# A change to a kernel

A Trainium2 kernel in Tile for eight cores. Each change is traced through the code before it is run; then its result is given, and at the end why.

## The reference

~~~python
import math
import jax, jax.numpy as jnp
from jax import lax
import numpy as np
D_MODEL = 1024
BATCH = 1
SEQ = 512
DEPTH = 1
D_A = 512
HEAD_DIM_A = 128
N_HEADS_A = D_A // HEAD_DIM_A
CHUNK_A = 64
N_HEADS_B = 8
HEAD_DIM_B = 64
D_B = N_HEADS_B * HEAD_DIM_B
IDX_HEADS = 8
IDX_DIM = 64
TOPK_MAX = 256
Q_BLOCK = 128
N_BUCKETS = 32
MAX_DISTANCE = 128
ALPHA = (2 * DEPTH) ** 0.25
BETA = (8 * DEPTH) ** -0.25
LN_EPS = 1e-5
RMS_EPS = 1e-6
SPLITS = [D_A, D_A, D_A, D_A, D_B, D_B, D_B, D_B, IDX_HEADS * IDX_DIM, IDX_DIM, IDX_HEADS, D_MODEL, D_MODEL]
N_IN = sum(SPLITS)
kernel_name = "hgrn2_dsa_gated_hybrid_deepnorm"
def layer_norm(x, g, b):
    xf = x.astype(jnp.float32)
    mu = jnp.mean(xf, axis=-1, keepdims=True)
    var = jnp.mean(jnp.square(xf - mu), axis=-1, keepdims=True)
    return ((xf - mu) * lax.rsqrt(var + LN_EPS) * g.astype(jnp.float32) + b.astype(jnp.float32)).astype(x.dtype)
def t5_bucket(dist):
    max_exact = N_BUCKETS // 2
    d = jnp.maximum(dist, 0)
    df = jnp.maximum(d, 1).astype(jnp.float32)
    large = max_exact + (jnp.log(df / max_exact) / math.log(MAX_DISTANCE / max_exact)
                         * (N_BUCKETS - max_exact)).astype(jnp.int32)
    large = jnp.minimum(large, N_BUCKETS - 1)
    return jnp.where(d < max_exact, d, large)
def hgrn2_mix(q, f_logit, i, lb):
    B, L, _ = q.shape
    nc = L // CHUNK_A
    f32 = jnp.float32
    fl = f_logit.astype(f32)
    lbf = lb.astype(f32)
    log_f = jnp.logaddexp(jnp.log(lbf), jnp.log1p(-lbf) + jax.nn.log_sigmoid(fl))
    k = (1.0 - lbf) * jax.nn.sigmoid(-fl)
    def heads(t):
        return t.astype(f32).reshape(B, nc, CHUNK_A, N_HEADS_A, HEAD_DIM_A).transpose(1, 0, 3, 2, 4)
    qh, kh, vh, gh = heads(q), heads(k), heads(i), heads(log_f)
    bcum = jnp.cumsum(gh, axis=-2)
    causal = jnp.tril(jnp.ones((CHUNK_A, CHUNK_A), dtype=bool))[:, :, None]
    def step(S, inp):
        qc, kc, vc, bc = inp
        o_inter = jnp.einsum('bhtk,bhkv->bhtv', qc * jnp.exp(bc), S)
        diff = bc[:, :, :, None, :] - bc[:, :, None, :, :]
        decay = jnp.where(causal, jnp.exp(jnp.where(causal, diff, 0.0)), 0.0)
        scores = jnp.einsum('bhtk,bhtsk,bhsk->bhts', qc, decay, kc)
        o = o_inter + jnp.einsum('bhts,bhsv->bhtv', scores, vc)
        b_last = bc[:, :, -1:, :]
        S = jnp.exp(b_last[:, :, 0, :, None]) * S + jnp.einsum('bhsk,bhsv->bhkv', kc * jnp.exp(b_last - bc), vc)
        return S, o
    S0 = jnp.zeros((B, N_HEADS_A, HEAD_DIM_A, HEAD_DIM_A), f32)
    _, o = lax.scan(step, S0, (qh, kh, vh, bcum))
    return o.transpose(1, 0, 3, 2, 4).reshape(B, L, N_HEADS_A, HEAD_DIM_A)
def dsa_mix(q, k, v, q_idx, k_idx, w_idx, rel_bias):
    B, L, _ = q.shape
    f32 = jnp.float32
    topk = min(TOPK_MAX, L // 4)
    nb = L // Q_BLOCK
    kh = k.reshape(B, L, N_HEADS_B, HEAD_DIM_B)
    vh = v.reshape(B, L, N_HEADS_B, HEAD_DIM_B)
    kif = k_idx.astype(f32)
    key_pos = jnp.arange(L, dtype=jnp.int32)
    bidx = jnp.arange(B)[:, None, None]
    def to_blocks(t):
        return t.reshape(B, nb, Q_BLOCK, t.shape[-1]).transpose(1, 0, 2, 3)
    def block(args):
        qb, qib, wb, start = args
        qpos = start + jnp.arange(Q_BLOCK, dtype=jnp.int32)
        causal = key_pos[None, :] <= qpos[:, None]
        qi = qib.astype(f32).reshape(B, Q_BLOCK, IDX_HEADS, IDX_DIM)
        dots = jnp.einsum('bthd,bsd->bths', qi, kif) * (IDX_DIM ** -0.5)
        score = jnp.einsum('bth,bths->bts', wb.astype(f32) * (IDX_HEADS ** -0.5), jax.nn.relu(dots))
        score = jnp.where(causal[None], score, -jnp.inf)
        _, idx = lax.top_k(score, topk)
        valid = idx <= qpos[None, :, None]
        ks = kh[bidx, idx]
        vs = vh[bidx, idx]
        qh = qb.reshape(B, Q_BLOCK, N_HEADS_B, HEAD_DIM_B)
        logits = jnp.einsum('bthd,btkhd->bhtk', qh, ks).astype(f32) * (HEAD_DIM_B ** -0.5)
        bias = rel_bias[t5_bucket(qpos[None, :, None] - idx)].astype(f32)
        logits = logits + bias.transpose(0, 3, 1, 2)
        logits = jnp.where(valid[:, None], logits, -jnp.inf)
        p = jax.nn.softmax(logits, axis=-1)
        o = jnp.einsum('bhtk,btkhd->bthd', p.astype(vs.dtype), vs)
        return o.reshape(B, Q_BLOCK, D_B)
    starts = jnp.arange(nb, dtype=jnp.int32) * Q_BLOCK
    o = lax.map(block, (to_blocks(q), to_blocks(q_idx), to_blocks(w_idx), starts))
    return o.transpose(1, 0, 2, 3).reshape(B, L, D_B)
def hybrid_layer(x, w_in, b_in, w_up_a, w_up_b, w_out, lb, norm_a_g, rel_bias, ln_g, ln_b):
    B, L, _ = x.shape
    proj = jnp.einsum('bld,dn->bln', x, w_in) + b_in
    cuts = [int(c) for c in np.cumsum(SPLITS)[:-1]]
    qa, fa, ia, za, qb, kb, vb, zb, qi, ki, wi, ga, gb = jnp.split(proj, cuts, axis=-1)
    oa = hgrn2_mix(qa, fa, ia, lb)
    oa = oa * lax.rsqrt(jnp.mean(jnp.square(oa), axis=-1, keepdims=True) + RMS_EPS)
    oa = oa.reshape(B, L, D_A) * norm_a_g.astype(jnp.float32)
    ua = jnp.einsum('blc,cd->bld', (oa.astype(x.dtype) * jax.nn.silu(za)), w_up_a)
    ob = dsa_mix(qb, kb, vb, qi, ki, wi, rel_bias)
    ub = jnp.einsum('blc,cd->bld', ob * jax.nn.silu(zb), w_up_b)
    merged = jax.nn.sigmoid(ga) * ua + jax.nn.sigmoid(gb) * ub
    y = jnp.einsum('bld,de->ble', merged, w_out)
    return layer_norm(ALPHA * x + y, ln_g, ln_b)
def setup_float32(seed: int = 0) -> dict:
    key = jax.random.key(0)
    ks = jax.random.split(key, 12)
    f32 = jnp.float32
    x = jax.random.normal(ks[0], (BATCH, SEQ, D_MODEL), f32)
    w_in = jax.random.normal(ks[1], (DEPTH, D_MODEL, N_IN), f32) * D_MODEL ** -0.5
    b_in = jax.random.normal(ks[2], (DEPTH, N_IN), f32) * 0.02
    w_up_a = jax.random.normal(ks[3], (DEPTH, D_A, D_MODEL), f32) * (D_A ** -0.5) * BETA
    w_up_b = jax.random.normal(ks[4], (DEPTH, D_B, D_MODEL), f32) * (D_B ** -0.5) * BETA
    w_out = jax.random.normal(ks[5], (DEPTH, D_MODEL, D_MODEL), f32) * (D_MODEL ** -0.5) * BETA
    lb_logits = jax.random.normal(ks[6], (DEPTH, D_A), f32) * 0.5
    norm_a_g = 1.0 + 0.02 * jax.random.normal(ks[7], (DEPTH, D_A), f32)
    rel_bias = jax.random.normal(ks[8], (N_BUCKETS, N_HEADS_B), f32) * 0.5
    ln_g = 1.0 + 0.02 * jax.random.normal(ks[9], (DEPTH, D_MODEL), f32)
    ln_b = 0.02 * jax.random.normal(ks[10], (DEPTH, D_MODEL), f32)
    return {"x": x, "w_in": w_in, "b_in": b_in, "w_up_a": w_up_a, "w_up_b": w_up_b, "w_out": w_out,
            "lb_logits": lb_logits, "norm_a_g": norm_a_g, "rel_bias": rel_bias, "ln_g": ln_g, "ln_b": ln_b}
def reference_float32(x, w_in, b_in, w_up_a, w_up_b, w_out, lb_logits, norm_a_g, rel_bias, ln_g, ln_b):
    lbs = jnp.cumsum(jax.nn.softmax(lb_logits.astype(jnp.float32), axis=0), axis=0)
    lbs = lbs - lbs[0:1]
    h = x
    for layer in range(DEPTH):
        h = hybrid_layer(h, w_in[layer], b_in[layer], w_up_a[layer], w_up_b[layer], w_out[layer],
                         lbs[layer], norm_a_g[layer], rel_bias, ln_g[layer], ln_b[layer])
    return h
_drawn_inputs = setup_float32
def setup_float32(seed=0):
    import zlib
    import numpy as np
    out = dict(_drawn_inputs(seed))
    spreads = {}
    factors = {'b_in': 8.0,
     'w_up_b': 2.876,
     'norm_a_g': 8.0,
     'rel_bias': 8.0,
     'ln_g': 2.845,
     'ln_b': 2.92}
    for name, (base, spread) in spreads.items():
        noise = np.random.default_rng([zlib.crc32(name.encode()), seed]).standard_normal(out[name].shape)
        drawn = base * np.exp(spread * noise) if base else spread * noise
        out[name] = __import__('jax').numpy.asarray(drawn.astype(out[name].dtype))
    for name, factor in factors.items():
        out[name] = (out[name] * factor).astype(out[name].dtype)
    return out
def setup_inputs():
    return {k: jnp.asarray(v).astype(jnp.bfloat16) for k, v in setup_float32(0).items()}
def reference(**inputs):
    out = reference_float32(**{k: v.astype(jnp.float32) for k, v in inputs.items()})
    return jax.tree.map(lambda v: v.astype(jnp.bfloat16), out)
~~~

## The kernel

This version passes the check below. Parts that the changes do not touch are left out, as marked.

~~~python
import math
import numpy as np
import ml_dtypes
import concourse.bass as bass
from concourse import mybir
BF = mybir.dt.bfloat16
F32 = mybir.dt.float32
A = mybir.AluOpType
AF = mybir.ActivationFunctionType
AX = mybir.AxisListType
GROUPS = [list(range(8))]
ALPHA = 2.0 ** 0.25
BIG = -1e30
NEG = -3e38
def input_shard_spec():
    return {}
def _bucket(d):
    d = np.maximum(d, 0)
    df = np.maximum(d, 1).astype(np.float32)
    large = 16 + (np.log(df / np.float32(16)) / np.float32(math.log(128 / 16)) * np.float32(16)).astype(np.int32)
    large = np.minimum(large, 31)
    return np.where(d < 16, d, large)
def _consts():
    bf = ml_dtypes.bfloat16
    t = np.arange(128)
    lev = np.zeros((128, 9, 128), np.float32)
    msk = np.zeros((128, 8, 128), np.float32)
    for L in range(7):
        H = 64 >> L
        B = 2 * H
        mid = (t // B) * B + H
        for c in range(128):
            if c >= mid[c]:
                lev[(t >= mid[c]) & (t <= c), L, c] = 1
            else:
                lev[(t >= c) & (t < mid[c]), L, c] = 1
        msk[:, L, :] = ((t[:, None] // B) == (t[None, :] // B)) & (t[:, None] < mid[:, None]) & (t[None, :] >= mid[None, :])
    lev[:, 7, :] = t[:, None] <= t[None, :]
    lev[:, 8, :] = t[:, None] >= t[None, :]
    msk[:, 7, :] = t[:, None] == t[None, :]
    ident = np.eye(128, dtype=np.float32)
    oh = np.zeros((32, 1024), np.float32)
    bk = _bucket(511 - np.arange(1024))
    oh[bk, np.arange(1024)] = 1
    cm = np.zeros((8, 128, 256), np.float32)
    for r in range(8):
        p = np.arange(128)
        half, hf, i = p // 64, (p % 64) // 32, p % 32
        pos = 256 * hf + 32 * r + i
        s = 256 * half[:, None] + np.arange(256)[None, :]
        cm[r] = np.where(s <= pos[:, None], 0.0, BIG)
    flag = np.zeros((8, 128, 1), np.float32)
    flag[1::2] = 1.0
    pair = ((t % 64)[:, None] == (t % 64)[None, :]).astype(np.float32) / 1024.0
    return dict(lev=lev.reshape(128, 1152).astype(bf), msk=msk.reshape(128, 1024).astype(bf), ident=ident.astype(bf),
                oh=oh.astype(bf), cm=cm.astype(bf), flag=flag, pair=pair)
def kernel(tc, ins, outs):
    nc = tc.nc
    out = outs[0]
    C = _consts()
    D = {k: nc.inline_tensor(np.ascontiguousarray(v), name="c_" + k) for k, v in C.items()}
    vhd = nc.vector.partition_id() % 2
    gpid = nc.gpsimd.partition_id()
    w_in = ins["w_in"][0].rearrange("(a p) n -> p a n", p=128)
    b_in = ins["b_in"]
    x = ins["x"][0]
    dma = nc.sync.dma_start
    pe, act, dve, pool = nc.tensor, nc.scalar, nc.vector, nc.gpsimd
# ... lines 69 to 76 stand in the diff
            return sb.tile(shape, dt, name=name)
        def PM(name, shape=(128, 512), dt=F32):
            return pm.tile(list(shape), dt, name=name, tag="pm")
# ... lines 80 to 89 stand in the diff
        dma(out=ident, in_=D["ident"][:, :])
        dma(out=wki[:], in_=w_in[:, :, 4608:4680])
        dma(out=bqi[0:1, :], in_=b_in[:, 4096:4680])
        spid = nc.scalar.partition_id()
# ... lines 94 to 99 stand in the diff
        jd = pid // 2
        act.preload_act_table_set("natural_log_exp_and_others")
        cm = T("cm", [128, 256])
# ... lines 103 to 117 stand in the diff
                dma(out=relb[:], in_=ins["rel_bias"][:, :])
                dma(out=oh[:], in_=D["oh"][:, :])
# ... lines 120 to 132 stand in the diff
        lev = T("lev", [128, 1152])
        wgt = T("wgt", [128, 8, 256])
        relb = T("relb", [32, 8])
# ... lines 136 to 142 stand in the diff
        wub = T("wub", [128, 4, 1024])
        wo = T("wo", [128, 8, 1024])
        upa = ins["w_up_a"][0].rearrange("(a p) d -> p a d", p=128)
        upb = ins["w_up_b"][0].rearrange("(a p) d -> p a d", p=128)
        wov = ins["w_out"][0].rearrange("(a p) d -> p a d", p=128)
        def late_load(tile, src, a, hold):
            act.copy(tile[0:1, a, 0:1], hold)
            dma(out=tile[:, a:a + 2, :], in_=src[:, a:a + 2, :])
        o1 = T("o1", [128, 512])
# ... lines 152 to 162 stand in the diff
        pool.memset(qsc[0:64, :], 0.125)
        pool.memset(qsc[64:128, :], 1.0)
        epr = T("epr", [128, 2], F32)
        pool.memset(epr[:, 0:1], 1e-6)
        pool.memset(epr[:, 1:2], 4e-5)
        lst = T("lst", [128, 129], F32)
        pool.memset(lst[:, 0:1], 3e38)
        pa = T("pa", [128, 2, 64])
        pb = T("pb", [128, 2, 64])
        for e in range(2):
            pool.tensor_copy(pa[:, e, :], ident[:, 0:64])
            pool.tensor_copy(pb[:, e, :], ident[:, 64:128])
        i2 = T("i2", [128, 64])
        pool.tensor_tensor(i2[:], ident[:, 0:64], ident[:, 64:128], A.add)
        nid = T("nid", [128, 128])
        pool.tensor_scalar(nid[:], ident, -1.0, None, A.mult)
        prv = T("prv", [128, 128])
        pool.tensor_copy(prv[:].rearrange("p (a i) -> p a i", i=32), ident.rearrange("p (a i) -> p a i", i=32)[:, :, ::-1])
        qz = T("qz", [128, 2, 8, 64])
# ... lines 182 to 191 stand in the diff
            pe.transpose(tp[:, k, :], xmy[:, k * 128:(k + 1) * 128], ident)
        xTm = T("xTm", [128, 8, 64])
        xo = xTm[:].rearrange("p (c k) m -> p k c m", c=2)
        xi = tp[:].rearrange("p k (c m) -> p k c m", c=2)
        dve.tensor_copy(xo[:, 0:2], xi[:, 0:2])
        act.copy(xo[:, 2:4], xi[:, 2:4])
        wki2 = T("wki2", [128, 8, 2, 64])
        bki2 = T("bki2", [128, 2, 64])
        for d in range(2):
            dve.tensor_copy(wki2[:, :, d, :], wki[:, :, 0:64])
            dve.tensor_copy(bki2[:, d, :], bqi[:, 512:576])
        ps = PM("ps", (128, 64))
        for k in range(8):
            pe.matmul(ps[:], lhsT=wki2[:, k].rearrange("p a b -> p (a b)"), rhs=xTm[:, k, :], start=(k == 0), stop=False)
# ... lines 206 to 212 stand in the diff
            inc = cc.remote_dma_broadcast_einops(kia[:], kim[:], remote_sem=cc.sems[0], repeat="R p f -> S p R f")
            cc.wait_inc(cc.sems[0], inc, acquire=[kia[:]])
        with tc.collective(replica_groups=GROUPS, shared_outs=[xTa[:]], sems=1, stream="xT") as cc:
            inc = cc.remote_dma_broadcast_einops(xTa[:], xTm[:].rearrange("p k m -> p (k m)"), remote_sem=cc.sems[0], repeat="R p f -> S p R f")
            cc.wait_inc(cc.sems[0], inc, acquire=[xTa[:]])
        xt5 = xTa[:].rearrange("p r (k h i) -> p r k h i", k=8, h=2)
        def x_nat(k):
            return xt5[:, :, k, :, :].rearrange("p r h i -> p h r i")
        def x_rank(k):
            return xTa[:].rearrange("p r (k m) -> p r k m", k=8)[:, :, k, :]
        ps = PM("ps", (128, 4, 64))
        for c in range(4):
            for k in range(8):
                pe.matmul(ps[:, c, :], lhsT=wqi[:, k, c * 128:c * 128 + 128], rhs=xTm[:, k, :], start=(k == 0), stop=False)
            pe.matmul(ps[:, c, :], lhsT=bqi[:, c * 128:c * 128 + 128], rhs=o1[:, 0:64], start=False, stop=True)
        dve.tensor_copy(qib[0:64, :, 0:64], ps[0:64, :, :])
        act.copy(qib[64:128, :, 64:128], ps[64:128, :, :])
# ... lines 230 to 236 stand in the diff
        dve.tensor_copy(wsel[64:128, :], psv[:, :, 1])
# ... lines 238 to 244 stand in the diff
        for c in range(4):
# ... lines 246 to 252 stand in the diff
        for h in range(2):
# ... lines 254 to 266 stand in the diff
            m8 = lst[:, 1 + 8 * i:9 + 8 * i]
            dve.max(m8, cur[:])
            if i < 15:
                dve.match_replace(wk[:], m8, cur[:], NEG)
            cur = wk
        lb = T("lb", [64, 129], F32)
        dve.tensor_copy(lb[:], lst[64:128, :])
        cand = T("cand", [64, 129], F32)
        dve.tensor_tensor(cand[:], lst[0:64, :], lb[:, ::-1], A.min)
        red = T("red", [64, 1], F32)
        dve.tensor_reduce(red[:], cand[:], AX.X, A.max)
        thr = T("thr", [128, 1], F32)
# ... lines 279 to 285 stand in the diff
        hi = T("hi", [128, 2, 128])
# ... lines 287 to 303 stand in the diff
        dve.tensor_tensor(flo[:], fps, fhi[:], A.subtract)
        kv = T("kv", [128, 512])
# ... lines 306 to 320 stand in the diff
            cc.wait_inc(cc.sems[0], inc, acquire=[kva[:]])
        rev = T("rev", [8, 1024])
        for h in range(2):
            ps = PM("ps", (8, 512))
            pe.matmul(ps[:], lhsT=relb[:], rhs=oh[:, h * 512:h * 512 + 512], start=True, stop=True)
            act.copy(rev[:, h * 512:h * 512 + 512], ps[:])
        dtab = dr.tile([8, 1024], BF, name="dtab")
        dma(out=dtab[:, :], in_=rev[:])
        for hp in range(2):
            for hf in range(2):
                off = (7 - pid) * 32 + (511 - 256 * hf - 224 - 31)
                n = 256 * (hf + 1)
                v = dtab[hp:hp + 1, bass.ds(off, n)]
                src = bass.AP(v.tensor, v.offset, [[1, 32], [2048, 4], [1, n]])
                dma(out=bias[hp * 64 + hf * 32:hp * 64 + hf * 32 + 32, :, 0:n], in_=src)
        q2s = T("q2s", [128, 8, 64])
# ... lines 337 to 345 stand in the diff
        for a in range(2):
            late_load(wua, upa, 2 * a, q2s[0:1, 0, 0:1])
# ... lines 348 to 365 stand in the diff
                    ps = PM("ps", (128, 4, 128))
                    pf = ps[:].rearrange("p a b -> p (a b)")
                    pe.matmul(pf, lhsT=hi[:, b, :], rhs=lev[:, h * 512:h * 512 + 512], start=True, stop=False)
                    for l in range(4):
                        L = 4 * h + l
                        if L == 7:
                            continue
                        H = 64 >> L
                        o = ps[:, l, :].rearrange("p (n t h) -> p n t h", t=2, h=H)[:, :, 0, :]
                        rh = nid[:].rearrange("p (n t h) -> p n t h", t=2, h=H)[:, :, 0, :]
                        for z in (fhi, flo):
# ... lines 377 to 400 stand in the diff
            qv = qT[:].rearrange("p b (n t h) -> p b n t h", t=2, h=H)[:, :, :, 1, :]
            pool.tensor_tensor(ev, ev, qv, A.mult)
        pool.tensor_tensor(E[:, :, 7, :], E[:, :, 7, :], qT[:], A.mult)
        Pm = T("Pm", [128, 2, 8, 128])
        for b in range(2):
            for h in range(2):
                pg = PM("ps", (128, 4, 128))
                for l in range(4):
                    L = 4 * h + l
# ... lines 410 to 421 stand in the diff
        zbx = T("zbx", [128, 4, 64])
        zv = q2d[:].rearrange("p (j h) m -> p j h m", h=2)
        with tc.issue_after(last_E.ins):
# ... lines 425 to 445 stand in the diff
        for b in range(2):
            for L in range(8):
                pe.matmul(oT[:, b, :], lhsT=V[:, b, :], rhs=Pm[:, b, L, :], start=(L == 0), stop=False)
            pe.matmul(oT[:, b, :], lhsT=Sb[:, b, :], rhs=E[:, b, 7, :], start=False, stop=True)
        oTf = oT[:].rearrange("p a b -> p (a b)")
        sq = T("sq", [128, 256])
        act.activation(sq[:], oTf, AF.Square)
        ps = PM("ps", (128, 256))
        pe.matmul(ps[:], lhsT=avg[:], rhs=sq[:], start=True, stop=True)
        rm = T("rm", [128, 256], F32)
# ... lines 456 to 466 stand in the diff
        with tc.collective(replica_groups=GROUPS, shared_outs=[oad[:]], sems=1, stream="oa") as cc:
            inc = cc.remote_dma_broadcast_einops(oad[:], oas[:], remote_sem=cc.sems[0], rearrange="R p S f -> S p R f")
            cc.wait_inc(cc.sems[0], inc, acquire=[oad[:]])
        pool.tensor_copy(qz[0:64, 0, :, :], q2d[0:64, :, :])
        pool.tensor_copy(qz[64:128, 1, :, :], q2d[0:64, :, :])
        mx = T("mx", [128, 4], F32)
        sm = T("sm", [128, 4], F32)
        rv = T("rv", [128, 4], F32)
        Pr = T("Pr", [128, 4, 512])
        PT = T("PT", [128, 4, 4, 128])
        ov = pw.tile([128, 4, 64], F32, name="ov", tag="acc")
        penb = pen[:]
        for p in range(4):
            ps = PM("ps")
            pe.matmul(ps[:], lhsT=prv[:], rhs=bias[:, p, :], start=True, stop=False)
            for th in range(2):
                for e in range(2):
                    pe.matmul(ps[e * 64:e * 64 + 64, th * 256:th * 256 + 256], lhsT=qz[:, th, 2 * p + e, :], rhs=kva[:, 2 * p + e, 0:256], start=False, stop=False)
            pe.matmul(ps[:, 0:256], lhsT=pa[:].rearrange("p a b -> p (a b)"), rhs=penb, start=False, stop=False)
            pe.matmul(ps[:, 256:512], lhsT=pb[:].rearrange("p a b -> p (a b)"), rhs=penb, start=False, stop=True)
            dve.tensor_reduce(mx[:, p:p + 1], ps[:], AX.X, A.max, negate=True)
            with tc.issue_after(last_silu.ins):
                act.activation(Pr[:, p, :], ps[:], AF.Exp, bias=mx[:, p:p + 1], accum_out=sm[:, p:p + 1])
            dve.reciprocal(rv[:, p:p + 1], sm[:, p:p + 1])
            dve.tensor_scalar(Pr[:, p, :], Pr[:, p, :], rv[:, p:p + 1], None, A.mult)
            tp = pt.tile([128, 4, 128], BF, name="tp", tag="tp")
            for t in range(4):
                pe.transpose(tp[:, t, :], Pr[:, p, t * 128:t * 128 + 128], ident)
            (dve.tensor_copy if p == 2 else act.copy)(PT[:, p, :, :], tp[:])
            for e in range(2):
                for t in range(4):
                    pe.matmul(ov[e * 64:e * 64 + 64, p, :], lhsT=kva[:, 2 * p + e, 256 + 64 * t:320 + 64 * t], rhs=PT[:, p, t, e * 64:e * 64 + 64], start=(t == 0), stop=(t == 3))
        obT = T("obT", [128, 4, 64])
        dve.tensor_tensor(obT[:], ov[:], zbx[:], A.mult)
        ua = PM("ps", (128, 8, 64))
        oav = oad[:].rearrange("p (j h) i -> p j (h i)", h=2)
        for d in range(8):
            for c in range(4):
                pe.matmul(ua[:, d, :], lhsT=wua[:, c, d * 128:d * 128 + 128], rhs=oav[:, c, :], start=(c == 0), stop=(c == 3))
        ta = T("ta", [128, 512])
        dve.scalar_tensor_tensor(ta[:].rearrange("p (r f) -> p r f", r=4), a2d[:, 0:4, :], 1.0, ua[:].rearrange("p (r e) f -> p r (e f)", r=4), A.add, A.mult)
        ub = PM("ps", (128, 8, 64))
        for d in range(8):
            for c in range(4):
                pe.matmul(ub[:, d, :], lhsT=wub[:, c, d * 128:d * 128 + 128], rhs=obT[:, c, :], start=(c == 0), stop=(c == 3))
        mT = T("mT", [128, 8, 64])
        dve.scalar_tensor_tensor(mT[:].rearrange("p (r e) f -> p r (e f)", r=4), a2d[:, 4:8, :], 1.0, ub[:].rearrange("p (r e) f -> p r (e f)", r=4), A.add, A.mult)
        mTf = mT[:].rearrange("p a b -> p (a b)")
        dve.tensor_tensor(mTf, mTf, ta[:], A.add)
        lgb = []
        for n in range(2):
            ps = PM("ps")
            for c in range(2):
                pe.matmul(ps[c * 64:c * 64 + 64, :], lhsT=o1[0:1, 0:64], rhs=lrow[:, n, c * 512:c * 512 + 512], start=True, stop=True)
            t_ = T("lgb%d" % n, [128, 512])
            act.copy(t_[:], ps[:])
            lgb.append(t_)
        ps = PM("ps")
        for d in range(8):
            for c in range(2):
                pe.matmul(ps[c * 64:c * 64 + 64, :], lhsT=mT[:, d, :], rhs=wo[:, d, c * 512:c * 512 + 512], start=(d == 0), stop=(d == 7))
        rr = T("rr", [128, 512], F32)
        st = T("st", [128, 2], F32)
        junk = T("junk", [128, 512])
        dve.scalar_tensor_tensor(rr[:], xmy[:], 2.0 * ALPHA, ps[:], A.mult, A.add, accum_out=st[:, 0:1])
        act.activation(junk[:], rr[:], AF.Square, accum_out=st[:, 1:2])
        ps = PM("ps", (128, 2))
        pe.matmul(ps[:], lhsT=pair[:], rhs=st[:], start=True, stop=True)
        s2 = T("s2", [128, 4], F32)
        dve.tensor_copy(s2[:, 0:2], ps[:])
        dve.scalar_tensor_tensor(s2[:, 2:3], s2[:, 0:1], s2[:, 0:1], s2[:, 1:2], A.mult, A.subtract)
        dve.tensor_scalar(s2[:, 2:3], s2[:, 2:3], 0.0, None, A.min)
        act.activation(s2[:, 3:4], s2[:, 2:3], AF.Ln, bias=epr[:, 1:2], scale=-1.0)
        act.activation(s2[:, 3:4], s2[:, 3:4], AF.Exp, scale=-0.5)
        nr = T("nr", [128, 512], F32)
        dve.scalar_tensor_tensor(nr[:], rr[:], s2[:, 0:1], lgb[0][:], A.subtract, A.mult)
        yo = T("yo", [128, 512])
        dve.scalar_tensor_tensor(yo[:], nr[:], s2[:, 3:4], lgb[1][:], A.mult, A.add)
        ya = T("ya", [128, 8, 512])
        with tc.collective(replica_groups=GROUPS, shared_outs=[ya[:]], sems=1, stream="out") as cc:
            inc = cc.remote_dma_broadcast_einops(ya[:], yo[:], remote_sem=cc.sems[0], repeat="R p f -> S p R f")
            cc.wait_inc(cc.sems[0], inc, acquire=[ya[:]])
# ... lines 549 to 552 left out
~~~

## The check

Each version is built for the chip and then run in the instruction-level simulator with its race detector on. The run must end, and the outputs must be finite and agree with the reference within bounds. A version can fail by a data race, a semaphore race, a deadlock, NaN or inf, wrong values, a read of memory that it has not written, or a refusal by the build. The simulator fills memory that was never written with NaN and refuses most reads of bytes that still belong to an earlier tile. Tile gives a tile its slot at its first write; tiles of one tag take their slots in the order in which the code first writes them, while other ready work may be reordered; a deadlock over slots is found when the kernel is built.

## Change 1, to the kernel above

~~~diff
--- before.py
+++ after.py
@@ -69,8 +69,8 @@
     from contextlib import ExitStack
     with ExitStack() as es:
         sb = es.enter_context(tc.sbuf_pool(name="sb", bufs=1))
-        pt = es.enter_context(tc.psum_pool(name="pt", bufs=1))
-        pm = es.enter_context(tc.psum_pool(name="pm", bufs=5))
+        pt = es.enter_context(tc.psum_pool(name="pt", bufs=2))
+        pm = es.enter_context(tc.psum_pool(name="pm", bufs=4))
         pw = es.enter_context(tc.psum_pool(name="pw", bufs=1))
         dr = es.enter_context(tc.tile_pool(name="dr", bufs=1, space=bass.MemoryType.DRAM))
         def T(name, shape, dt=BF):
@@ -80,10 +80,10 @@
         ident_t = T("ident", [128, 128])
         ident = ident_t[:]
         bqi = T("bqi", [128, 584])
-        pool.memset(bqi[:], 0.0)
-        br4 = T("br4", [128, 4, 128])
-        br64 = T("br64", [128, 4, 64])
-        bgt = T("bgt", [128, 256])
+        dve.memset(bqi[:], 0.0)
+        bfi = T("bfi", [128, 2, 128])
+        brc = T("brc", [128, 7])
+        bcf = T("bcf", [128, 7], F32)
         xmy = T("xmy", [128, 512])
         wki = T("wki", [128, 8, 72])
         wqi = T("wqi", [128, 8, 512])
@@ -94,6 +94,15 @@
         for c in range(2):
             v = x[bass.ds(spid * 32, 32), c * 512:c * 512 + 512]
             nc.scalar.dma_start(out=xmy[c * 64:c * 64 + 64, :], in_=bass.AP(x.tensor, v.offset, [[262144, 2], [1024, 32], [1, 512]]))
+        def bcol(p0, n, c, off):
+            nc.scalar.dma_start(out=brc[p0:p0 + n, c:c + 1], in_=b_in[:, bass.ds(off, n)].rearrange("o p -> p o"))
+        for p0, c, s0 in ((0, 0, 1), (64, 0, 2), (0, 1, 0), (64, 1, 3)):
+            bcol(p0, 64, c, spid * 64 + 2048 + 512 * s0)
+        bcol(0, 128, 2, spid // 2 * 128)
+        bcol(0, 128, 3, spid // 2 * 128 + 1536)
+        for d in range(2):
+            bcol(0, 128, 4 + d, spid * 256 + 4680 + 128 * d)
+        nc.scalar.dma_start(out=brc[:, 6:7], in_=ins["norm_a_g"][:, bass.ds(spid // 2 * 128, 128)].rearrange("o p -> p o"))
         for a in range(4):
             dma(out=wqi[:, 2 * a:2 * a + 2, :], in_=w_in[:, 2 * a:2 * a + 2, 4096:4608])
         pid = nc.sync.partition_id()
@@ -103,15 +112,14 @@
         dma(out=cm[:], in_=D["cm"][bass.ds(pid, 1), :, :].rearrange("o p c -> (o p) c"))
         w4 = T("w4", [128, 4, 8, 128])
         w64 = T("w64", [128, 8, 4, 64])
+        dma(out=w4[:, 1, :, :], in_=w_in[:, :, bass.ds(jd * 128 + 512, 128)])
+        dma(out=bfi[0:1, :, :], in_=b_in[:, 512:1536].rearrange("o (s c) -> o s c", s=2)[:, :, bass.ds(jd * 128, 128)])
         def load_s(s):
             return dma(out=w4[:, s, :, :], in_=w_in[:, :, bass.ds(jd * 128 + 512 * s, 128)])
         def load_64(i, s):
             dma(out=w64[:, :, i, :], in_=w_in[:, :, bass.ds(pid * 64 + 2048 + 512 * s, 64)])
-            dma(out=br64[0:1, i, :], in_=b_in[:, bass.ds(pid * 64 + 2048 + 512 * s, 64)])
         def early_loads(after):
             with tc.issue_after(after.ins):
-                load_s(2)
-                dma(out=br4[0:1, :, :], in_=b_in[:, 0:2048].rearrange("o (s c) -> o s c", s=4)[:, :, bass.ds(jd * 128, 128)])
                 load_64(0, 1)
                 load_64(1, 2)
                 dma(out=lev[:], in_=D["lev"][:, :])
@@ -120,13 +128,11 @@
                 load_64(2, 0)
                 load_64(3, 3)
                 load_s(0)
-                dma(out=bgt[0:1, :], in_=b_in[:, bass.ds(pid * 256 + 4680, 256)])
                 for a in range(2):
                     dma(out=wgt[:, 4 * a:4 * a + 4, :], in_=w_in[:, 4 * a:4 * a + 4, bass.ds(pid * 256 + 4680, 256)])
                 load_s(3)
                 dma(out=msk[:], in_=D["msk"][:, :])
                 dma(out=flag[:], in_=D["flag"][bass.ds(pid, 1), :, :].rearrange("o p c -> (o p) c"))
-                dma(out=gro[:], in_=ins["norm_a_g"][:, bass.ds(jd * 128, 128)].rearrange("o p -> p o"))
                 dma(out=pair[:], in_=D["pair"][:, :])
                 dma(out=lrow[:, 0, :], in_=ins["ln_g"][0:1, :])
                 dma(out=lrow[:, 1, :], in_=ins["ln_b"][0:1, :])
@@ -136,7 +142,6 @@
         oh = T("oh", [32, 1024])
         msk = T("msk", [128, 1024])
         flag = T("flag", [128, 1], F32)
-        gro = T("gro", [128, 1])
         pair = T("pair", [128, 128], F32)
         lrow = T("lrow", [1, 2, 1024])
         wua = T("wua", [128, 4, 1024])
@@ -152,11 +157,9 @@
         pool.memset(o1[:], 1.0)
         qib = T("qib", [128, 4, 128])
         pool.memset(qib[:], 0.0)
-        pool.memset(br4[:], 0.0)
-        pool.memset(br64[:], 0.0)
-        pool.memset(bgt[:], 0.0)
         dm = T("dm", [128, 512])
         dve.memset(dm[:], 0.0)
+        dve.memset(bfi[:], 0.0)
         avg = T("avg", [128, 128])
         pool.memset(avg[:], 1.0 / 128)
         qsc = T("qsc", [128, 1], F32)
@@ -182,10 +185,13 @@
         pool.memset(qz[0:64, 1, :, :], 0.0)
         pool.memset(qz[64:128, 0, :, :], 0.0)
         bias = T("bias", [128, 4, 512])
+        pool.tensor_copy(bcf[:], brc[:])
+        pool.tensor_scalar(bcf[0:64, 1:2], bcf[0:64, 1:2], 0.125, None, A.mult)
+        pool.tensor_scalar(bcf[:, 4:6], bcf[:, 4:6], 0.5, None, A.mult)
         for hp in range(2):
             pool.memset(bias[hp * 64:hp * 64 + 32, :, 256:512], 0.0)
         dum = pw.tile([128, 512], F32, name="dum", tag="acc")
-        for n in range(4):
+        for n in range(3):
             pe.matmul(dum[:], lhsT=dm[:, 0:128], rhs=dm[:], start=True, stop=True)
         tp = pt.tile([128, 4, 128], BF, name="tp", tag="tp")
         for k in range(4):
@@ -206,7 +212,7 @@
         pe.matmul(ps[:], lhsT=bki2[:].rearrange("p a b -> p (a b)"), rhs=o1[:, 0:64], start=False, stop=True)
         kim = T("kim", [128, 64])
         act.copy(kim[:], ps[:])
-        act.copy(w4[0:1, 1, 0, 0:1], kim[0:1, 0:1])
+        act.copy(w4[0:1, 2, 0, 0:1], kim[0:1, 0:1])
         kia = T("kia", [128, 8, 64])
         xTa = T("xTa", [128, 8, 512])
         with tc.collective(replica_groups=GROUPS, shared_outs=[kia[:]], sems=1, stream="ki") as cc:
@@ -230,7 +236,7 @@
         ps = PM("ps", (64, 8))
         for k in range(8):
             pe.matmul(ps[:], lhsT=xTm[:, k, :], rhs=wki[:, k, 64:72], start=(k == 0), stop=False)
-        pe.matmul(ps[:], lhsT=o1[:, 0:64], rhs=bqi[:, 576:584], start=False, stop=True)
+        lastw = pe.matmul(ps[:], lhsT=o1[:, 0:64], rhs=bqi[:, 576:584], start=False, stop=True)
         wsel = T("wsel", [128, 4], F32)
         psv = ps[:].rearrange("p (a b) -> p a b", b=2)
         dve.tensor_copy(wsel[0:64, :], psv[:, :, 0])
@@ -238,7 +244,8 @@
         wd = T("wd", [128, 4, 64])
         for c in range(4):
             dve.tensor_scalar(wd[:, c, :], i2[:], wsel[:, c:c + 1], None, A.mult)
-        for n in range(8):
+        with tc.issue_after(lastw.ins):
+          for n in range(9):
             pe.matmul(dum[:], lhsT=dm[:, 0:128], rhs=dm[:], start=True, stop=True)
         rl = T("rl", [128, 4, 512])
         kin = kia[:].rearrange("p r (h i) -> p h r i", h=2)
@@ -246,7 +253,7 @@
             ps = PM("ps")
             pe.matmul(ps[:], lhsT=qib[:, c, :], rhs=kin, start=True, stop=True)
             if c % 2:
-                dve.tensor_scalar(rl[:, c, :], ps[:], 0.0, None, A.max)
+                lastrl = dve.tensor_scalar(rl[:, c, :], ps[:], 0.0, None, A.max)
             else:
                 act.activation(rl[:, c, :], ps[:], AF.Relu)
         sc = pw.tile([128, 256], F32, name="sc", tag="sc")
@@ -254,13 +261,12 @@
             o = sc[h * 64:h * 64 + 64, :]
             pe.matmul(o, lhsT=ident[:, h * 64:h * 64 + 64], rhs=cm[:], start=True, stop=False)
             for c in range(4):
-                pe.matmul(o, lhsT=wd[:, c, :], rhs=rl[:, c, h * 256:h * 256 + 256], start=False, stop=(c == 3))
-        first = load_s(1)
+                lastsc = pe.matmul(o, lhsT=wd[:, c, :], rhs=rl[:, c, h * 256:h * 256 + 256], start=False, stop=(c == 3))
+        first = load_s(2)
         early_loads(first)
-        for n in range(4):
-            pe.matmul(dum[:], lhsT=dm[:, 0:128], rhs=dm[:], start=True, stop=True)
         xTh = T("xTh", [128, 8, 8, 32])
-        dve.tensor_copy(xTh[:].rearrange("p k r i -> p r k i"), xt5[:, :, :, bass.ds(vhd, 1), :].rearrange("p r k h i -> p r k (h i)"))
+        with tc.issue_after(lastrl.ins):
+          dve.tensor_copy(xTh[:].rearrange("p k r i -> p r k i"), xt5[:, :, :, bass.ds(vhd, 1), :].rearrange("p r k h i -> p r k (h i)"))
         wk = T("wk", [128, 256], F32)
         cur = sc
         for i in range(16):
@@ -279,7 +285,7 @@
         for h in range(2):
             dve.tensor_scalar(thr[h * 64:h * 64 + 64, :], red[:], -1e29, None, A.max)
         pen = T("pen", [128, 256])
-        dve.tensor_scalar(pen[:], sc[:], thr[:], BIG, A.is_lt, A.mult)
+        penop = dve.tensor_scalar(pen[:], sc[:], thr[:], BIG, A.is_lt, A.mult)
         fhi = T("fhi", [128, 2, 128])
         flo = T("flo", [128, 2, 128])
         V = T("V", [128, 2, 128])
@@ -287,17 +293,21 @@
         lo = T("lo", [128, 2, 128])
         sp = T("sp", [128, 2, 128], F32)
         lf = T("lf", [128, 2, 128], F32)
-        ps = PM("ps", (128, 2, 256))
-        for t in range(2):
-            for k in range(8):
-                pe.matmul(ps[:, t, :], lhsT=xTh[:, k, 4 * t:4 * t + 4, :].rearrange("p r i -> p (r i)"), rhs=w4[:, 1:3, k, :], start=(k == 0), stop=False)
-            pe.matmul(ps[:, t, :], lhsT=o1[:, 0:128], rhs=br4[:, 1:3, :].rearrange("p a b -> p (a b)"), start=False, stop=True)
-        fps = ps[:, :, 0:128]
+        fi = []
+        with tc.issue_after(lastsc.ins):
+            for n in range(2):
+                ps = PM("ps", (128, 2, 128))
+                for t in range(2):
+                    for k in range(8):
+                        pe.matmul(ps[:, t, :], lhsT=xTh[:, k, 4 * t:4 * t + 4, :].rearrange("p r i -> p (r i)"), rhs=w4[:, 1 + n, k, :], start=(k == 0), stop=False)
+                    pe.matmul(ps[:, t, :], lhsT=o1[:, 0:128], rhs=bfi[:, n, :], start=False, stop=True)
+                fi.append(ps)
+        fps = fi[0][:]
         act.activation(sp[:], fps, AF.Abs)
         act.activation(sp[:], sp[:], AF.Exp, scale=-1.0)
         last_ln = act.activation(sp[:], sp[:], AF.Ln, bias=1.0)
         act.copy(fhi[:], fps)
-        act.copy(V[:], ps[:, :, 128:256])
+        act.copy(V[:], fi[1][:])
         dve.scalar_tensor_tensor(lf[:], fps, 0.0, sp[:], A.min, A.subtract)
         dve.tensor_copy(hi[:], lf[:])
         dve.tensor_tensor(lo[:], lf[:], hi[:], A.subtract)
@@ -306,15 +316,14 @@
         kvt = T("kvt", [128, 512])
         ps = PM("ps")
         for k in range(8):
-            pe.matmul(ps[:], lhsT=w64[:, k, 0:2, :].rearrange("p a b -> p (a b)"), rhs=x_nat(k), start=(k == 0), stop=False)
-        pe.matmul(ps[:], lhsT=br64[:, 0:2, :].rearrange("p a b -> p (a b)"), rhs=o1[:], start=False, stop=True)
-        act.copy(kvt[:], ps[:])
+            pe.matmul(ps[:], lhsT=w64[:, k, 0:2, :].rearrange("p a b -> p (a b)"), rhs=x_nat(k), start=(k == 0), stop=(k == 7))
+        act.activation(kvt[64:128, :], ps[64:128, :], AF.Identity, bias=bcf[64:128, 0:1])
         for h in range(2):
-            pool.tensor_copy(kv[h * 64:h * 64 + 64, 0:256], kvt[0:64, h * 256:h * 256 + 256])
-        tp = pt.tile([128, 4, 128], BF, name="tp", tag="tp")
+            act.activation(kv[h * 64:h * 64 + 64, 0:256], ps[0:64, h * 256:h * 256 + 256], AF.Identity, bias=bcf[0:64, 0:1])
+        tp = pt.tile([128, 4, 64], BF, name="tp", tag="tp")
         for t in range(4):
-            pe.transpose(tp[:, t, :], kvt[:, t * 128:t * 128 + 128], ident)
-        act.copy(kv[:, 256:512].rearrange("p (a b) -> p a b", a=4), tp[:, :, 64:128])
+            pe.transpose(tp[:, t, :], kvt[64:128, t * 128:t * 128 + 128], ident[64:128, 64:128])
+        act.copy(kv[:, 256:512].rearrange("p (a b) -> p a b", a=4), tp[:])
         kva = T("kva", [128, 8, 512])
         with tc.collective(replica_groups=GROUPS, shared_outs=[kva[:]], sems=1, stream="kv") as cc:
             inc = cc.remote_dma_broadcast_einops(kva[:], kv[:], remote_sem=cc.sems[0], repeat="R p f -> S p R f")
@@ -337,9 +346,8 @@
         q2d = T("q2d", [128, 8, 64])
         ps = PM("ps", (128, 8, 64))
         for k in range(8):
-            pe.matmul(ps[:], lhsT=w64[:, k, 2:4, :].rearrange("p a b -> p (a b)"), rhs=x_rank(k), start=(k == 0), stop=False)
-        pe.matmul(ps[:], lhsT=br64[:, 2:4, :].rearrange("p a b -> p (a b)"), rhs=o1[:], start=False, stop=True)
-        act.activation(q2s[:], ps[:], AF.Copy, scale=qsc[:])
+            pe.matmul(ps[:], lhsT=w64[:, k, 2:4, :].rearrange("p a b -> p (a b)"), rhs=x_rank(k), start=(k == 0), stop=(k == 7))
+        act.activation(q2s[:], ps[:], AF.Identity, scale=qsc[:], bias=bcf[:, 1:2])
         with tc.collective(replica_groups=GROUPS, shared_outs=[q2d[:]], sems=1, stream="q2") as cc:
             inc = cc.remote_dma_broadcast_einops(q2d[:], q2s[:], remote_sem=cc.sems[0], rearrange="R p S f -> S p R f")
             cc.wait_inc(cc.sems[0], inc, acquire=[q2d[:]])
@@ -348,18 +356,35 @@
         qT = T("qT", [128, 2, 128])
         ps = PM("ps", (128, 256))
         for k in range(8):
-            pe.matmul(ps[:], lhsT=w4[:, 0, k, :], rhs=xTh[:, k].rearrange("p r i -> p (r i)"), start=(k == 0), stop=False)
-        pe.matmul(ps[:], lhsT=br4[:, 0, :], rhs=o1[:, 0:256], start=False, stop=True)
-        act.copy(qT[:].rearrange("p a b -> p (a b)"), ps[:])
+            pe.matmul(ps[:], lhsT=w4[:, 0, k, :], rhs=xTh[:, k].rearrange("p r i -> p (r i)"), start=(k == 0), stop=(k == 7))
+        act.activation(qT[:].rearrange("p a b -> p (a b)"), ps[:], AF.Identity, bias=bcf[:, 2:3])
         E = T("E", [128, 2, 9, 128])
-        kh = T("kh", [128, 2, 128])
-        dc = T("dc", [128, 2], F32)
+        kh = T("kh", [128, 3, 128])
+        dc = T("dc", [128, 1], F32)
         if True:
-            ps = PM("ps", (128, 2, 128))
-            for b in range(2):
-                for e, (m, z) in enumerate([(lev[:, 1024:1152], hi), (lev[:, 1024:1152], lo), (nid[:], fhi), (nid[:], flo)]):
-                    pe.matmul(ps[:, b, :], lhsT=m, rhs=z[:, b, :], start=(e == 0), stop=(e == 3))
+            ps = PM("ps", (128, 3, 128))
+            sf = lev[:, 1024:1152]
+            for n, (b, extra) in enumerate([(0, False), (0, True), (1, False)]):
+                mm = [(sf, hi, b), (sf, lo, b), (nid[:], fhi, b), (nid[:], flo, b)]
+                if extra:
+                    mm += [(o1[:, 0:128], hi, 1), (o1[:, 0:128], lo, 1)]
+                for e, (m, z, bb) in enumerate(mm):
+                    pe.matmul(ps[:, n, :], lhsT=m, rhs=z[:, bb, :], start=(e == 0), stop=(e == len(mm) - 1))
             act.activation(kh[:], ps[:], AF.Exp)
+            pss = PM("ps", (128, 2, 128))
+            pe.matmul(pss[:, 0, :], lhsT=kh[:, 1, :], rhs=V[:, 0, :], start=True, stop=False)
+            pe.matmul(pss[:, 0, :], lhsT=kh[:, 2, :], rhs=V[:, 1, :], start=False, stop=True)
+            pe.matmul(pss[:, 1, :], lhsT=kh[:, 0, :], rhs=V[:, 0, :], start=True, stop=True)
+            snd = T("snd", [128, 128])
+            act.copy(snd[:], pss[:, 0, :])
+            psb = T("psb", [128, 128], F32)
+            act.copy(psb[:], pss[:, 1, :])
+            for a in range(2):
+                late_load(wo, wov, 2 * a, snd[0:1, 0:1])
+            Sg = T("Sg", [128, 8, 128])
+            with tc.collective(replica_groups=GROUPS, shared_outs=[Sg[:]], sems=1, stream="S") as cc:
+                inc = cc.remote_dma_broadcast_einops(Sg[:], snd[:], remote_sem=cc.sems[0], repeat="R p f -> S p R f")
+                cc.wait_inc(cc.sems[0], inc, acquire=[Sg[:]])
             ps8 = PM("ps", (128, 2, 128))
             for b in range(2):
                 for h in range(2):
@@ -377,24 +402,11 @@
                             pe.matmul(o, lhsT=z[:, b, :], rhs=rh, start=False, stop=False)
                     pe.matmul(pf, lhsT=lo[:, b, :], rhs=lev[:, h * 512:h * 512 + 512], start=False, stop=True)
                     act.activation(E[:, b, 4 * h:4 * h + 4, :], ps[:], AF.Exp)
-                    if h == 1:
-                        act.activation(dc[:, b:b + 1], ps[:, 3, 127:128], AF.Exp)
+                    if h == 1 and b == 0:
+                        act.activation(dc[:], ps[:, 3, 127:128], AF.Exp)
                 for e, (m, z) in enumerate([(ident, hi), (ident, lo), (nid[:], fhi), (nid[:], flo)]):
                     pe.matmul(ps8[:, b, :], lhsT=z[:, b, :], rhs=m, start=(e == 0), stop=(e == 3))
             last_E = act.activation(E[:, :, 8, :], ps8[:], AF.Exp)
-        pss = PM("ps", (128, 2, 128))
-        for b in range(2):
-            pe.matmul(pss[:, b, :], lhsT=kh[:, b, :], rhs=V[:, b, :], start=True, stop=True)
-        psb = T("psb", [128, 128], F32)
-        act.copy(psb[:], pss[:, 0, :])
-        snd = T("snd", [128, 128])
-        dve.scalar_tensor_tensor(snd[:], psb[:], dc[:, 1:2], pss[:, 1, :], A.mult, A.add)
-        for a in range(2):
-            late_load(wo, wov, 2 * a, snd[0:1, 0:1])
-        Sg = T("Sg", [128, 8, 128])
-        with tc.collective(replica_groups=GROUPS, shared_outs=[Sg[:]], sems=1, stream="S") as cc:
-            inc = cc.remote_dma_broadcast_einops(Sg[:], snd[:], remote_sem=cc.sems[0], repeat="R p f -> S p R f")
-            cc.wait_inc(cc.sems[0], inc, acquire=[Sg[:]])
         for L in range(7):
             H = 64 >> L
             ev = E[:, :, L, :].rearrange("p b (n t h) -> p b n t h", t=2, h=H)[:, :, :, 1, :]
@@ -410,12 +422,18 @@
                     lh = E[:, b, L, :] if L < 7 else E[:, b, 8, :]
                     rh = E[:, b, L, :] if L < 7 else qT[:, b, :]
                     pe.matmul(pg[:, l, :], lhsT=lh, rhs=rh, start=True, stop=True)
-                dve.tensor_tensor(Pm[:, b, 4 * h:4 * h + 4, :], pg[:], msk[:, h * 512:h * 512 + 512].rearrange("p (a b) -> p a b", a=4), A.mult)
+                mk = msk[:, h * 512:h * 512 + 512].rearrange("p (a b) -> p a b", a=4)
+                if b == 0:
+                    act.copy(Pm[:, b, 4 * h:4 * h + 4, :], pg[:])
+                    pool.tensor_tensor(Pm[:, b, 4 * h:4 * h + 4, :], Pm[:, b, 4 * h:4 * h + 4, :], mk, A.mult)
+                else:
+                    with tc.issue_after(penop.ins):
+                        dve.tensor_tensor(Pm[:, b, 4 * h:4 * h + 4, :], pg[:], mk, A.mult)
         Sb = T("Sb", [128, 2, 128])
         pool.tensor_scalar(Sb[:, 0, :].unsqueeze(1), Sg[:, bass.ds(gpid // 2 * 2, 1), :], flag[:], None, A.mult)
         s1 = T("s1", [128, 128], F32)
-        pool.tensor_scalar(s1[:], Sb[:, 0, :], dc[:, 0:1], None, A.mult)
-        pool.tensor_tensor(Sb[:, 1, :], s1[:], psb[:], A.add)
+        pool.tensor_scalar(s1[:], Sb[:, 0, :], dc[:], None, A.mult)
+        lastS = pool.tensor_tensor(Sb[:, 1, :], s1[:], psb[:], A.add)
         a2s = T("a2s", [128, 8, 128])
         a2d = T("a2d", [128, 8, 128])
         zsg = T("zsg", [128, 256])
@@ -425,21 +443,20 @@
             for d in range(2):
                 ps = PM("ps", (128, 8, 64))
                 for k in range(8):
-                    pe.matmul(ps[:], lhsT=wgt[:, k, d * 128:d * 128 + 128], rhs=x_rank(k), start=(k == 0), stop=False)
-                pe.matmul(ps[:], lhsT=bgt[:, d * 128:d * 128 + 128], rhs=o1[:], start=False, stop=True)
-                act.activation(a2s[:, :, 64 * d:64 + 64 * d], ps[:], AF.Tanh, scale=0.5)
+                    pe.matmul(ps[:], lhsT=wgt[:, k, d * 128:d * 128 + 128], rhs=x_rank(k), start=(k == 0), stop=(k == 7))
+                act.activation(a2s[:, :, 64 * d:64 + 64 * d], ps[:], AF.Tanh, scale=0.5, bias=bcf[:, 4 + d:5 + d])
             ps = PM("ps", (128, 256))
             for k in range(8):
-                pe.matmul(ps[:], lhsT=w4[:, 3, k, :], rhs=xTh[:, k].rearrange("p r i -> p (r i)"), start=(k == 0), stop=False)
-            pe.matmul(ps[:], lhsT=br4[:, 3, :], rhs=o1[:, 0:256], start=False, stop=True)
-            act.activation(zsg[:], ps[:], AF.Silu)
+                pe.matmul(ps[:], lhsT=w4[:, 3, k, :], rhs=xTh[:, k].rearrange("p r i -> p (r i)"), start=(k == 0), stop=(k == 7))
+            act.activation(zsg[:], ps[:], AF.Silu, bias=bcf[:, 3:4])
             for e in range(2):
                 zz = act.activation(zbx[e * 64:e * 64 + 64, :, :], zv[64:128, :, e, :], AF.Silu)
             with tc.issue_after(zz.ins):
                 last_silu = act.preload_act_table_set("natural_log_exp_and_others")
-        with tc.collective(replica_groups=GROUPS, shared_outs=[a2d[:]], sems=1, stream="a2") as cc:
-            inc = cc.remote_dma_broadcast_einops(a2d[:], a2s[:], remote_sem=cc.sems[0], rearrange="R p S f -> S p R f")
-            cc.wait_inc(cc.sems[0], inc, acquire=[a2d[:]])
+        with tc.issue_after(lastS.ins):
+            with tc.collective(replica_groups=GROUPS, shared_outs=[a2d[:]], sems=1, stream="a2") as cc:
+                inc = cc.remote_dma_broadcast_einops(a2d[:], a2s[:], remote_sem=cc.sems[0], rearrange="R p S f -> S p R f")
+                cc.wait_inc(cc.sems[0], inc, acquire=[a2d[:]])
         for a in range(2):
             late_load(wub, upb, 2 * a, a2s[0:1, 0, 0:1])
         oT = pw.tile([128, 2, 128], F32, name="oT", tag="acc")
@@ -456,11 +473,9 @@
         with tc.issue_after(last_silu.ins):
             act.activation(rm[:], ps[:], AF.Ln, bias=epr[:, 0:1])
             act.activation(rm[:], rm[:], AF.Exp, scale=-0.5)
-        gna = T("gna", [128, 1], F32)
-        pool.tensor_copy(gna[:], gro[:])
         pool.tensor_tensor(rm[:], rm[:], zsg[:], A.mult)
         oas = T("oas", [128, 8, 32])
-        dve.scalar_tensor_tensor(oas[:].rearrange("p a b -> p (a b)"), oTf, gna[:], rm[:], A.mult, A.mult)
+        dve.scalar_tensor_tensor(oas[:].rearrange("p a b -> p (a b)"), oTf, bcf[:, 6:7], rm[:], A.mult, A.mult)
         for a in range(2):
             late_load(wo, wov, 4 + 2 * a, oas[0:1, 0, 0:1])
         oad = T("oad", [128, 8, 32])
~~~

### Trace

1. Hunks in order.
- Pools: `pt` bufs 1 to 2, `pm` 5 to 4.
- Setup: `br4`, `br64`, `bgt` go; `bfi`, `brc`, `bcf` come; the `bqi` memset moves to DVE.
- Loads: `bcol` DMAs and one of `norm_a_g`, all on the scalar queue, fill `brc`. At top level the sync queue loads `w4[:, 1]` and `bfi[0:1]`; the bias DMAs and `load_s(2)` leave `early_loads`.
- Memsets: `dve.memset(bfi[:], 0.0)` is added after the `dm` memset; `bcf` is built on pool.
- The marker and `first` change from slot 1 to slot 2 of `w4`; dummy matmuls and `xTh` get `issue_after`.
- The f/i projection is split into two PSUM tiles with `bfi` as bias.
- k/v, q/z, qT, gates and za take their bias from `bcf`; the v transpose uses 64 partitions.
- `kh` gets three planes; the S exchange moves earlier; `dc` has one column.
- The `b == 0` mask goes through ACT and pool; the `b == 1` mask is queued behind `penop`. The a2 send is queued behind `lastS`. `gna` becomes `bcf[:, 6:7]`.

2. PSUM banks: before, pt 1 + pm 5 + pw (`acc`, `sc`) 2 = 8. Now 2 + 4 + 2 = 8. Space closes.

3. Can four `pm` slots deadlock? The two `fi` tiles are live together and are freed by `lf`, `fhi`, `flo` and `V`, which need no later `pm` tile. In the decay block the `kh` tile and `pss` come first. The first two are freed by the `kh` exponential and by the `snd` and `psb` copies. `ps8`, first written after the two `b == 0` loop tiles, holds one slot until `last_E`, and the `b == 1` loop tiles take theirs from the other three; each loop tile is freed by its own exponentials. The `b == 1` `pg` tiles wait for `penop`, which reads `sc` and `thr`; `sc` is in the `pw` pool. No cycle shows.

4. Is every byte of `brc` written before `pool.tensor_copy(bcf[:], brc[:])`? Columns 0 and 1 are loaded as 64 + 64 rows each; columns 2, 3, 4, 5 and 6 as 128 rows each. All seven are full, and the loads precede the copy in the code.

5. Are the offsets right? The slots of `w64` are (0,1), (1,2), (2,0), (3,3), that is k, v, q, z. `bcol` puts 1 (k) and 2 (v) in column 0, 0 (q) and 3 (z) in column 1, at `spid * 64 + 2048 + 512 * s0`. For rank 3, k is at 192 + 2560 = 2752, as the weight load has. qa is at `jd*128`, za at 1536 + `jd*128`, the gates at 4680 + 256 r + 128 d. They agree.

6. ACTIVATE is func(scale * in + bias), per the Trainium skill's ScalarE page. So the q bias must be pre-scaled by 0.125, and `bcf[0:64, 1:2]` is. The tanh gates use scale 0.5 with bias halved in columns 4 and 5. z has scale 1 and an unscaled bias. These hold.

7. Now `bfi`. At top level, directly after `w64 = T(...)`, stands `dma(out=bfi[0:1, :, :], in_=b_in[:, 512:1536]...)`. It is not inside `load_s` or `early_loads`; those definitions start after it. Much later, also at top level, stands `dve.memset(bfi[:], 0.0)`, next to `dve.memset(dm[:], 0.0)`. Does the memset come first?

8. The code writes the DMA first and the memset second, and both cover partition 0 of `bfi`. Tile tracks the write-after-write pair in trace order, so the memset waits for the DMA. It then clears all 128 partitions, row 0 with the biases included. No later printed line writes `bfi`. For contrast, `bqi` has its memset before `dma(out=bqi[0:1, :], ...)`, and the old `br4` had its memset before the DMA because that DMA ran in `early_loads(first)`, called after the score matmuls.

9. The reader is `pe.matmul(ps[:, t, :], lhsT=o1[:, 0:128], rhs=bfi[:, n, :], start=False, stop=True)`. With `bfi` all zero it adds 0 for n = 0 (f) and n = 1 (i), t = 0 and 1. So `fps` is x·W_f without its bias and `V` is x·W_i without its bias, on every core. All is finite and ordered, so neither a race nor NaN follows.

10. How large is it? `b_in` is 0.02 normal times 8, so about 0.16 per column, against projections of unit spread. `V` misses about 16 percent of its spread in a constant per column, and a constant over tokens adds up in the state while random parts average out. The forget logits are shifted too. `norm_a_g` is about 8, which makes branch a heavy: `ua` is of order 1 to 2, and after gate and `w_out` it stays a sizeable part of `y` beside 1.19·x. A shift of several percent in the normalised output follows, well above bf16 rounding. The exact bounds are not printed.

11. Remaining places. `w4` slots: 1 early, 2 by `first`, 0 and 3 in `early_loads`; complete. The marker writes `w4[0:1, 2, 0, 0:1]` before `load_s(2)`, which overwrites it.

12. `kh` plane 1 sums the suffix of block 0 plus `o1`ᵀ·(hi, lo) of block 1, the total of block 1. `pss[:, 0]` therefore equals the old dc1·S0 + S1. `pss[:, 1]` is plane 0 with V0, which is `psb`. The second `start=True` in that bank clears bits only, after group 0 is finished, so its data stays, as the PSUM page states. `dc` is used for block 0 only.

13. The v transpose takes `kvt[64:128, ...]` with `ident[64:128, 64:128]`, giving [128, 64] per t, written in bf16 to a [128, 4, 64] tile; `kvt[64:128]` is written just before. Pool masks `Pm` in SBUF, not in PSUM, which is legal. The a2 send, queued behind `lastS`, needs the S exchange, `flag`, `dc` and `psb`, none of which needs a2.

14. Weighing: slots, ordering and operands close. One fault is certain on every schedule: the late memset of `bfi` wipes the f and i biases. The forecast is finite but wrong output; the only doubt is whether the bounds are loose enough to let it through.

Verdict before the run: it gives wrong values (chance of passing: 13 in 100).

### Result

The version gave wrong values.

~~~text
AssertionError: relative error 1.527255e-01 > 2e-2
assert 0.15272554717678097 < 0.02
~~~

## Trying a fix

Steps 7 to 9 found this fault. The message's relative error 1.527255e-01, against 2e-2, fits finite output whose f and i projections lack the biases erased from `bfi`. A repair must zero `bfi` before the DMA fills row 0, without clearing it afterwards.

~~~diff
--- before.py
+++ after.py
@@ -83,4 +83,5 @@
         dve.memset(bqi[:], 0.0)
         bfi = T("bfi", [128, 2, 128])
+        dve.memset(bfi[:], 0.0)
         brc = T("brc", [128, 7])
         bcf = T("bcf", [128, 7], F32)
@@ -160,5 +161,4 @@
         dm = T("dm", [128, 512])
         dve.memset(dm[:], 0.0)
-        dve.memset(bfi[:], 0.0)
         avg = T("avg", [128, 128])
         pool.memset(avg[:], 1.0 / 128)
~~~

The DMA now follows the memset and waits for it, so row 0 holds both biases and the other 127 rows hold zero when the matmuls read them. The tile count and the bytes are unchanged, and the added wait is on DVE work that needs nothing later, so no cycle arises. The remaining risk is a second numerical fault hidden under the error of 0.15; the rebuilt `kh` planes, bias columns and v transpose agree with the old arithmetic, which makes that unlikely. Chance of passing: 90 in 100.

The patched version passed the check.

The run confirms that moving the memset ahead of the DMA is enough in the simulator; the patched version was not run on a chip. It cures the fault and gives up no part of the change. "A repair must zero `bfi` before the DMA" is too strong: a matmul of `o1[0:1, 0:128]` with `bfi[0:1, n, :]` and no memset would also serve, as the `lgb` matmuls read one row.

## Why change 1 failed

The rule that decides the case is that Tile keeps overlapping writes in the order in which the code writes them. A late memset therefore erases an earlier load, and no race is reported. The old `br4` was safe only because its load ran from `early_loads`, called after the memset; the new load was written at top level. A chip (not run) would be harmed too: the same order of writes loses the same biases.

The trace in hindsight. The forecast before the run was right. Steps 8 and 9 decided it, and they hold. The size estimate in step 10 rests on a guess about how the constant shift spreads; its "several percent" falls short of the measured error, though it pointed the right way. The doubt about the bounds is settled by the message. Step 10 also puts `ua` too low: `norm_a_g` of about 8, a silu of about 0.6 rms and BETA of about 0.59 give about 2.8, not 1 to 2. Step 7 has a slip of no weight: the `w4[:, 1]` load stands between `w64 = T(...)` and the `bfi` DMA. Step 14 found no second fault, and the patched version, which changes nothing but the place of the memset, passed.

To carry over. When a load, or a memset of the tile that it fills, is moved in a Tile kernel, check that any memset that covers loaded bytes still stands before the load: Tile keeps the written order of overlapping writes, so a later memset erases the loaded bytes that it covers.
